# A change to a kernel

A Trainium2 kernel in Tile for eight cores. Each change is traced through the code before it is run; then its result is given, and at the end why.

## The inputs

From the reference program:

~~~python
D_MODEL = 1024
BATCH = 1
SEQ = 256
DEPTH = 1
HG_HEADS = 4
HG_DK = 128
HG_DV = 128
HG_KEY_WIDTH = HG_HEADS * HG_DK
HG_WIDTH = HG_HEADS * HG_DV
HG_CHUNK = 64
MB_HEADS = 8
MB_DH = 64
MB_WIDTH = MB_HEADS * MB_DH
MB_BLOCK = 256
MB_TOPK = 3
MB_QCHUNK = 16
REL_BUCKETS = 32
REL_MAX_DIST = 128
N_GROUPS = 4
EXPERTS_PER_GROUP = 8
N_EXPERTS = N_GROUPS * EXPERTS_PER_GROUP
TOP_K = 2
EXPERT_HIDDEN = 512
MOE_BLOCK = 128
DN_ALPHA = (2.0 * DEPTH) ** 0.25
DN_BETA = (8.0 * DEPTH) ** -0.25
NORM_EPS = 1e-5
IN_SIZES = (HG_KEY_WIDTH, HG_KEY_WIDTH, HG_WIDTH, HG_WIDTH, MB_WIDTH, MB_WIDTH, MB_WIDTH, D_MODEL, D_MODEL)
IN_COLS = sum(IN_SIZES)
kernel_name = 'hybrid_hgrn2_moba_hmoe_block'
_drawn_inputs = setup_float32
def setup_float32(seed: int = 0) -> dict:
    key = jax.random.key(0)
    ks = jax.random.split(key, 20)
    f32 = jnp.float32
    L = DEPTH
    def normal(k, shape, std):
        return jax.random.normal(k, shape, f32) * std
    col_scale = jnp.concatenate([jnp.full((n,), s, f32) for n, s in
                                 zip(IN_SIZES, (1.0, 1.0, DN_BETA, 1.0, 1.0, 1.0, DN_BETA, 1.0, 1.0))])
    return {
        'x': normal(ks[0], (BATCH, SEQ, D_MODEL), 1.0),
        'w_in': normal(ks[1], (L, D_MODEL, IN_COLS), D_MODEL ** -0.5) * col_scale,
        'b_in': normal(ks[2], (L, IN_COLS), 0.02),
        'lb_logits': normal(ks[3], (L + 1, HG_KEY_WIDTH), 0.5),
        'hg_norm_g': 1.0 + normal(ks[4], (L, HG_WIDTH), 0.1),
        'rel_bias': normal(ks[5], (REL_BUCKETS, MB_HEADS), 0.5),
        'w_proj_a': normal(ks[6], (L, HG_WIDTH, D_MODEL), DN_BETA * HG_WIDTH ** -0.5),
        'w_proj_b': normal(ks[7], (L, MB_WIDTH, D_MODEL), DN_BETA * MB_WIDTH ** -0.5),
        'w_out': normal(ks[8], (L, D_MODEL, D_MODEL), DN_BETA * D_MODEL ** -0.5),
        'ln1_g': 1.0 + normal(ks[9], (L, D_MODEL), 0.1),
        'ln1_b': normal(ks[10], (L, D_MODEL), 0.02),
        'w_group': normal(ks[11], (L, D_MODEL, N_GROUPS), D_MODEL ** -0.5),
        'b_group': normal(ks[12], (L, N_GROUPS), 0.01),
        'w_expert': normal(ks[13], (L, D_MODEL, N_EXPERTS), D_MODEL ** -0.5),
        'b_expert': normal(ks[14], (L, N_EXPERTS), 0.01),
        'w_gate_up': normal(ks[15], (L, N_EXPERTS, D_MODEL, 2 * EXPERT_HIDDEN), D_MODEL ** -0.5),
        'w_down': normal(ks[16], (L, N_EXPERTS, EXPERT_HIDDEN, D_MODEL), DN_BETA * EXPERT_HIDDEN ** -0.5),
        'ln2_g': 1.0 + normal(ks[17], (L, D_MODEL), 0.1),
        'ln2_b': normal(ks[18], (L, D_MODEL), 0.02),
    }
def setup_float32(seed=0):
    import zlib
    import numpy as np
    out = dict(_drawn_inputs(seed))
    spreads = {}
    factors = {'b_in': 4.448,
     'lb_logits': 6.653,
     'hg_norm_g': 3.82,
     'rel_bias': 4.593,
     'b_group': 15.424,
     'b_expert': 22.48,
     'ln2_b': 2.925}
    for name, (base, spread) in spreads.items():
        noise = np.random.default_rng([zlib.crc32(name.encode()), seed]).standard_normal(out[name].shape)
        drawn = base * np.exp(spread * noise) if base else spread * noise
        out[name] = __import__('jax').numpy.asarray(drawn.astype(out[name].dtype))
    for name, factor in factors.items():
        out[name] = (out[name] * factor).astype(out[name].dtype)
    return out
def setup_inputs():
    return {k: jnp.asarray(v).astype(jnp.bfloat16) for k, v in setup_float32(0).items()}
~~~

## The kernel

This version passes the check below. Parts that the changes do not touch are left out, as marked.

~~~python
import contextlib
import math
import ml_dtypes
import numpy as np
import concourse.bass as bass
from concourse import mybir
BF = mybir.dt.bfloat16
F32 = mybir.dt.float32
ALU = mybir.AluOpType
ACTF = mybir.ActivationFunctionType
AX = mybir.AxisListType
ALPHA = 2.0 ** 0.25
EPS = 1e-5
LEVELS = (64, 32, 16, 8, 4, 2, 1)
CAP = 64
DEPTH = 4
N0, N1, N2, N3 = 2, 7, 5, 6
N4 = 48 - N0 - N1 - N2 - N3
GROUPS = [list(range(8))]
def input_shard_spec():
    A = ("core_a", "core_b", "hbm")
    return {
        "w_gate_up": (None, A, None, None),
        "w_down": (None, A, None, None),
        "w_out": (None, A, None),
        "w_proj_a": (None, None, A),
        "w_proj_b": (None, None, A),
    }
def _bucket(d):
    if d < 16:
        return d
    v = np.float32(np.log(np.float32(d) / np.float32(16))) / np.float32(math.log(128 / 16)) * np.float32(16)
    return min(16 + int(np.float32(v)), 31)
def _tables():
    cols, off = [], {}
    def put(name, arr):
        off[name] = sum(c.shape[1] for c in cols)
        cols.append(arr.reshape(128, -1).astype(np.float32))
    mk = np.zeros((32, 6, 32))
    for l, h in enumerate(LEVELS[2:]):
        for s in range(32):
            for t in range(32):
                if s // (2 * h) == t // (2 * h) and s % (2 * h) < h <= t % (2 * h):
                    mk[s, l, t] = 1
    mk[:, 5, :] = np.eye(32)
    put("mask", np.tile(mk.reshape(32, 192), (4, 1)))
    sel = np.zeros((128, 2, 2, 16))
# ... lines 48 to 56 left out
    put("seltok", st)
    oh = np.zeros((128, 384))
    for i in range(384):
        if i >= 128:
            oh[_bucket(i - 128), i] = 1
        else:
            oh[32, i] = -1e30
    put("oh", oh[:, ::-1])
    rw = np.zeros((128, 128))
    for m in range(128):
        rw[m // 16, m] = 1
    put("rows", rw)
    return np.concatenate(cols, 1).astype(ml_dtypes.bfloat16), off
def kernel(tc, ins, outs):
    nc = tc.nc
    out = outs[0]
    V, S, G, T, Q = nc.vector, nc.scalar, nc.gpsimd, nc.tensor, nc.sync
    tab, off = _tables()
    NT = tab.shape[1]
    tab_d = nc.inline_tensor(tab, name="k_tab")
    SYNC = mybir.DependencyInfo(mybir.DependencyClass.Sync, mybir.DependencyReason.DATA)
    def dep(a, b, why):
        tc.add_manual_dep(a.ins, b.ins.name, SYNC, reason=why)
    with (
        tc.tile_pool(name="w", bufs=1) as wp,
        tc.tile_pool(name="s", bufs=1) as sp,
        tc.tile_pool(name="ps", bufs=8, space=bass.MemoryType.PSUM) as pp,
        tc.tile_pool(name="dr", bufs=1, space=bass.MemoryType.DRAM) as dp,
    ):
        def sb(name, shape, dt=F32, tag=None):
            return sp.tile(shape, dt, name=name, tag=tag or name)
        def psf(name):
            return pp.tile([128, 512], F32, name=name, tag="ps")
        def psb(name):
            return pp.tile([128, 1024], BF, name=name, tag="ps")
        with contextlib.ExitStack() as ctx:
# ... lines 93 to 103 left out
            def xchg(k, dst, src, **kw):
                inc = cc.remote_dma_broadcast_einops(dst, src, remote_sem=se[k], **kw)
                cc.wait_inc(se[k], inc, acquire=[dst])
            S.preload_act_table_set("natural_log_exp_and_others")
            x = sb("x", [128, 2, 1024], BF)
            cst = sb("cst", [128, NT], BF)
            wi = wp.tile([128, 8, 960], BF, name="wi")
            bi = sb("bi", [1, 960], BF)
            ones = sb("ones", [128, 512], BF)
            xsrc = ins["x"][0].rearrange("(a p) d -> p a d", p=128)
            win = ins["w_in"][0]
            loads = []
            def paced(o, i, lag=3):
                c = Q.dma_start(out=o, in_=i)
                if len(loads) >= lag:
                    dep(c, loads[-lag], "keep the queues short")
                loads.append(c)
            def load_t(eng, name, w):
                eng.dma_start(out=cst[:, off[name] : off[name] + w], in_=tab_d[:, off[name] : off[name] + w])
            pq = nc.sync.partition_id()
            for a in range(2):
                S.dma_start(out=x[:, a], in_=xsrc[:, a])
            tms = sb("tms", [128, 128])
            G.iota(tms[:], pattern=[[1, 128]], base=0, channel_multiplier=-1, allow_small_or_imprecise_dtypes=True)
            V.memset(ones[:], 1.0)
            ident = sb("ident", [128, 128], BF)
            V.tensor_scalar(ident[:], tms[:], 0.0, None, ALU.is_equal)
            ident = ident[:]
            mown = sb("mown", [128, 8, 128], BF)
            V.tensor_scalar(mown[:, 7], tms[:], 0.0, None, ALU.is_ge)
            for l, h in enumerate(LEVELS):
                c_ = mown[:, 7].rearrange("p (n w) -> p n w", w=2 * h)
                V.tensor_tensor(out=mown[:, l].rearrange("p (n w) -> p n w", w=2 * h), in0=c_, in1=c_[:, :, h - 1 : h].broadcast_to([128, 64 // h, 2 * h]), op=ALU.not_equal)
            mprev = sb("mprev", [128, 128], BF)
            ltri = sb("ltri", [128, 128], BF)
            pv = nc.vector.partition_id()
            head = pq // 2
            hv = pv // 2
            segs, pos = {}, 0
            for name, base, n in (
                ("i", 1024 + head * 128, 128), ("f", 512 + head * 128, 128), ("g", 1536 + head * 128, 128),
                ("q", head * 128, 128), ("v", 3072 + pq * 64, 64), ("mq", 2048 + pq * 64, 64),
                ("mk", 2560 + pq * 64, 64), ("ga", 3584 + pq * 128, 128), ("gb", 4608 + pq * 128, 128),
            ):
                segs[name] = (pos, n, base)
                pos += n
            boff = {"q": 0, "f": 128, "i": 256, "g": 384, "mq": 512, "mk": 576, "v": 640, "ga": 704, "gb": 832}
            def load_w(name):
                p0, n, base = segs[name]
                paced(wi[:, :, p0 : p0 + n], win[:, bass.ds(base, n)].rearrange("(k p) n -> p k n", p=128))
            wgu = wp.tile([128, 4, 8, 1024], BF, name="wgu")
            rows = wgu[0:1, 3].rearrange("o k n -> o (k n)")
            lbr, ngr_, bir = rows[:, 0:1024], rows[:, 1024:1536], rows[:, 1536:7168]
            rbf = sb("rbf", [33, 8], BF)
            G.memset(rbf[:], 1.0)
            G.dma_start(out=lbr.rearrange("o (s n) -> o s n", s=2), in_=ins["lb_logits"][:, :].unsqueeze(0))
            G.dma_start(out=bir, in_=ins["b_in"][0:1, :])
            G.dma_start(out=rbf[0:32, :], in_=ins["rel_bias"][:, :])
            G.dma_start(out=cst[0:33, off["oh"] : off["oh"] + 512], in_=tab_d[0:33, off["oh"] : off["oh"] + 512])
            G.dma_start(out=ngr_, in_=ins["hg_norm_g"][0:1, :])
            load_w("f")
            G.tensor_scalar(mprev[:], tms[:], 0.0, None, ALU.is_lt)
            G.tensor_scalar(ltri[:], tms[:], 0.0, None, ALU.is_gt)
            load_w("q")
            Asb = sb("Asb", [128, 128], BF)
            G.memset(Asb[:], 0.0)
            nhalf = sb("nhalf", [128, 1])
            G.memset(nhalf[:], -0.5)
            epsr = sb("epsr", [128, 2])
            G.memset(epsr[:, 0:1], 0.0)
            G.memset(epsr[:, 1:2], EPS)
            par = sb("par", [128, 2])
            G.iota(par[:], pattern=[[1, 2]], base=0, channel_multiplier=0, allow_small_or_imprecise_dtypes=True)
            load_w("mq")
            load_w("mk")
            load_w("i")
            load_w("v")
# ... lines 181 to 183 left out
            wpa = wp.tile([128, 4, 128], BF, name="wpa")
            wpb = wp.tile([128, 4, 128], BF, name="wpb")
            wo = wp.tile([128, 1024], BF, name="wo")
            paced(wpa[:], ins["w_proj_a"][0].rearrange("(h p) n -> p h n", p=128))
            paced(wpb[:], ins["w_proj_b"][0].rearrange("(p j) n -> p j n", j=4))
            paced(wo[:], ins["w_out"][0])
            wd = wp.tile([128, 4, 4, 1024], BF, name="wd")
            chunks, parts = [], []
            for e in range(4):
                gu = ins["w_gate_up"][0, e].rearrange("(k p) n -> p k n", p=128)
                dn = ins["w_down"][0, e].rearrange("(k p) n -> p k n", p=128)
                for c in range(8):
                    parts.append((wgu[:, e, c], gu[:, c]))
                for c in range(4):
                    parts.append((wd[:, e, c], dn[:, c]))
            def stream(n, after=None):
                for i in range(n):
                    o, s_ = parts[len(chunks)]
                    c = Q.dma_start(out=o, in_=s_)
                    if i == 0 and after is not None:
                        dep(c, after, "leave the queues to the exchange")
                    prev = (loads + chunks)[-DEPTH]
                    dep(c, prev, "pace the weight stream")
                    chunks.append(c)
            stream(N0)
            jf = sb("jf", [128, 1])
            def warm(n):
                pw = psf("pwm")
                for _ in range(n):
                    T.matmul(pw[:], lhsT=ones[:, 0:128], rhs=ones[:], start=True, stop=True)
            warm(4)
            xT = sb("xT", [128, 8, 256], BF)
            for a in range(2):
                for kh in range(2):
                    pt_ = psb("xtp")
                    for k in range(4):
                        kk_ = 4 * kh + k
                        T.transpose(pt_[:, k * 128 : (k + 1) * 128], x[:, a, kk_ * 128 : (kk_ + 1) * 128], ident)
                    eng = V.tensor_copy if kh == 0 else S.copy
                    eng(xT[:, 4 * kh : 4 * kh + 4, a * 128 : (a + 1) * 128], pt_[:, 0:512].rearrange("p (k t) -> p k t", k=4))
            lbd = sb("lbd1", [1, 2, 128])
            l0 = lbr[:, bass.ds(hv * 128, 128)]
            l1 = lbr[:, bass.ds(hv * 128 + 512, 128)]
            V.tensor_tensor(out=lbd[:, 0], in0=l1, in1=l0, op=ALU.subtract)
            V.tensor_tensor(out=lbd[:, 1], in0=l0, in1=l1, op=ALU.subtract)
            V.tensor_scalar(lbd[:], lbd[:], 40.0, None, ALU.min)
            for b0, r0, n_, w_, d_ in ((0, 0, 4, 128, hv * 128), (512, 2048, 3, 64, pv * 64), (704, 3584, 2, 128, pv * 128)):
                src_ = bir[:, r0 : r0 + n_ * (512 if r0 < 3584 else 1024)].rearrange("o (s n) -> o s n", s=n_)
                V.tensor_copy(bi[0:1, b0 : b0 + n_ * w_].rearrange("o (s n) -> o s n", s=n_), src_[:, :, bass.ds(d_, w_)])
            xO = sb("xO", [128, 8, 128], BF)
            V.tensor_copy(xO[:], xT[:, :, bass.ds((pv % 2) * 128, 128)])
            V.tensor_copy(jf[:], par[:, bass.ds(pv % 2, 1)])
            rbt = sb("rbt", [33, 1], BF)
            V.tensor_copy(rbt[:], rbf[:, bass.ds(pv, 1)])
            ngr = sb("ngr", [1, 128], BF)
            V.tensor_copy(ngr[:], ngr_[:, bass.ds(hv * 128, 128)])
            def proj_tok(o, lhs, name):
                p0, n, _ = segs[name]
                for k in range(8):
                    T.matmul(o, lhsT=lhs[:, k], rhs=wi[:, k, p0 : p0 + n], start=(k == 0), stop=False)
                T.matmul(o, lhsT=ones[0:1, 0:128], rhs=bi[0:1, boff[name] : boff[name] + n], start=False, stop=True)
            def proj_col(o, rhs, name, ntok):
                p0, n, _ = segs[name]
                for k in range(8):
                    T.matmul(o, lhsT=wi[:, k, p0 : p0 + n], rhs=rhs[:, k], start=(k == 0), stop=False)
                T.matmul(o, lhsT=bi[0:1, boff[name] : boff[name] + n], rhs=ones[0:1, 0:ntok], start=False, stop=True)
            x0 = xT[:, :, 0:128]
            x1_ = xT[:, :, 128:256]
            def b2(ap, n):
                return ap.unsqueeze(1).broadcast_to([ap.shape[0], n, ap.shape[1]])
            def fl(ap):
                return ap.rearrange("p a b -> p (a b)")
            BIGE = float(2.0**62)
            S.activation(lbd[:], lbd[:], ACTF.Exp)
            S.activation(lbd[:], lbd[:], ACTF.Ln, bias=1.0)
            S.activation(lbd[:], lbd[:], ACTF.Exp, scale=-1.0)
            onef = sb("onef", [1, 128])
            G.memset(onef[:], 1.0)
            warm(2)
            pf = psf("pf")
            proj_tok(pf[:, 128:256], x0, "f")
            proj_tok(pf[:, 0:128], xO, "f")
            ef = sb("ef", [128, 2, 128])
            S.activation(fl(ef[:]), pf[:, 0:256], ACTF.Exp, scale=-1.0)
            V.tensor_scalar(ef[:], ef[:], BIGE, None, ALU.min)
            plb = psf("plb")
            T.matmul(plb[:, 0:256], lhsT=onef[:], rhs=fl(lbd[:]), start=True, stop=True)
            lb_ = plb[:, 0:128]
            oml = sb("oml", [128, 128])
            L1 = sb("L1", [128, 2, 128])
            L2 = sb("L2", [128, 2, 128])
            tl = sb("tl", [128, 2, 128])
            V.tensor_tensor(out=tl[:], in0=ef[:], in1=b2(lb_, 2), op=ALU.mult)
            S.activation(L1[:], ef[:], ACTF.Ln, bias=1.0)
            S.copy(oml[:], plb[:, 128:256])
            S.activation(L2[:], tl[:], ACTF.Ln, bias=1.0)
            pqt = psf("pqt")
            proj_col(pqt[:, 0:128], xO, "q", 128)
            ohp = psf("ohp")
            o_ = off["oh"]
            T.matmul(ohp[:, 0:384], lhsT=rbt[:].broadcast_to([33, 128]), rhs=cst[0:33, o_ : o_ + 384], start=True, stop=True)
            wrow = sb("wrow", [128, 384], BF)
            V.tensor_copy(wrow[:], ohp[:, 0:384])
            png = psf("png")
            T.matmul(png[:, 0:128], lhsT=ones[0:1, 0:128], rhs=ngr[:], start=True, stop=True)
            load_t(G, "mask", 192 + 64 + 128)
            tb = sb("tb", [128, 256], BF)
            w0 = wrow[0:1, :]
            G.dma_start(out=tb[:], in_=bass.AP(w0.tensor, w0.offset + 127, [[384, 1], [-1, 128], [1, 256]]))
            lf = sb("lf", [128, 2, 128])
            lhi = sb("lhi", [128, 2, 128], BF)
            llo = sb("llo", [128, 2, 128], BF)
            V.tensor_tensor(out=lf[:], in0=L2[:], in1=L1[:], op=ALU.subtract)
            V.tensor_copy(lhi[:], lf[:])
            V.tensor_tensor(out=llo[:], in0=lf[:], in1=lhi[:], op=ALU.subtract)
            rf = sb("rf", [128, 2, 128])
            S.activation(rf[:], L1[:], ACTF.Exp, scale=-1.0)
            G.tensor_tensor(out=ef[:], in0=ef[:], in1=b2(oml[:], 2), op=ALU.mult)
            xs = sb("xs", [128, 256], BF)
            xr4 = ins["x"][0].rearrange("(a s p) (q f) -> s a q p f", a=2, s=8, q=4)
            lnr = sb("lnr", [8, 4, 256], BF)
            pg_ = nc.gpsimd.partition_id()
            for a in range(2):
                G.dma_start(out=xs[64 * a : 64 * a + 64, :], in_=xr4[bass.ds(pg_, 1), a][0])
            for n, nm_ in enumerate(("ln1_g", "ln1_b", "ln2_g", "ln2_b")):
                ap0 = ins[nm_][0:1, :]
                G.dma_start(out=lnr[:, n, :], in_=bass.AP(ap0.tensor, ap0.offset, [[0, 2], [256, 4], [1, 256]]))
            wr = sb("wr", [128, 4, 2, 36], BF)
            wrg = sb("wrg", [128, 4, 2, 4], BF)
            wre = sb("wre", [128, 4, 2, 32], BF)
            G.dma_start(out=wrg[:].rearrange("p q h e -> p q (h e)"), in_=ins["w_group"][0].rearrange("(q p h) e -> p q (h e)", q=4, h=2))
            G.dma_start(out=wre[:].rearrange("p q h e -> p q (h e)"), in_=ins["w_expert"][0].rearrange("(q p h) e -> p q (h e)", q=4, h=2))
            br = sb("br", [1, 36], BF)
            G.dma_start(out=br[:, 0:4], in_=ins["b_group"][0:1, :])
            G.dma_start(out=br[:, 4:36], in_=ins["b_expert"][0:1, :])
            seltok = sb("seltok", [128, 128])
            G.tensor_copy(seltok[:], cst[:, off["seltok"] : off["seltok"] + 128])
            G.tensor_copy(wr[:, :, :, 0:4], wrg[:])
            G.tensor_copy(wr[:, :, :, 4:36], wre[:])
            iota = sb("iota", [128, CAP])
            G.iota(iota[:], pattern=[[1, CAP]], base=-1000, channel_multiplier=0, allow_small_or_imprecise_dtypes=True)
            eq = sb("eq", [128, 128])
            S.activation(eq[:], pqt[:, 0:128], ACTF.Exp, scale=-1.0)
            V.tensor_scalar(eq[:], eq[:], BIGE, None, ALU.min)
            S.activation(eq[:], eq[:], ACTF.Ln, bias=1.0)
            S.activation(eq[:], eq[:], ACTF.Exp, scale=-1.0)
# ... lines 330 to 332 left out
            V.tensor_tensor(out=qT[:], in0=pqt[:, 0:128], in1=eq[:], op=ALU.mult)
            pm = psf("pm")
            proj_col(pm[0:64, 0:256], xT, "mq", 256)
            E = sb("E", [128, 9, 128], BF)
            QE = sb("QE", [128, 8, 128], BF)
            KE = sb("KE", [128, 7, 128], BF)
            for hlf in (1, 0):
                pe = psf("pe")
                for src, st in ((lhi, True), (llo, False)):
                    T.matmul(pe[:], lhsT=src[:, 0], rhs=fl(mown[:, 4 * hlf : 4 * hlf + 4]), start=st, stop=not st)
                S.activation(fl(E[:, 4 * hlf : 4 * hlf + 4]), pe[:], ACTF.Exp)
                if hlf:
                    pk = psb("pk")
                    for a in range(2):
                        T.transpose(pk[:, a * 128 : (a + 1) * 128], kb[:, a], ident)
                    kT = sb("kT", [128, 2, 128], BF)
                    V.tensor_copy(fl(kT[:]), pk[:, 0:256])
            pe = psf("pe")
            for src, st in ((lhi, True), (llo, False)):
                T.matmul(pe[:, 0:128], lhsT=src[:, 1], rhs=mprev[:], start=st, stop=not st)
            S.activation(E[:, 8], pe[:, 0:128], ACTF.Exp)
            proj_col(pm[0:64, 256:512], xT, "mk", 256)
            V.tensor_tensor(out=QE[:, 4:8], in0=E[:, 4:8], in1=b2(qT[:], 4), op=ALU.mult)
            V.tensor_tensor(out=KE[:, 4:7], in0=E[:, 4:7], in1=b2(kT[:, 0], 3), op=ALU.mult)
            V.tensor_tensor(out=QE[:, 0:4], in0=E[:, 0:4], in1=b2(qT[:], 4), op=ALU.mult)
            V.tensor_tensor(out=KE[:, 0:4], in0=E[:, 0:4], in1=b2(kT[:, 0], 4), op=ALU.mult)
            KP = sb("KP", [128, 128], BF)
            V.tensor_tensor(out=KP[:], in0=E[:, 8], in1=kT[:, 1], op=ALU.mult)
            mq = sb("mq", [64, 256], BF)
            mk = sb("mk", [64, 256], BF)
            S.mul(mq[:], pm[0:64, 0:256], 0.125)
            S.copy(mk[:], pm[0:64, 256:512])
            pS = psf("pS")
            for b in range(4):
                sl = slice(32 * b, 32 * b + 32)
                for l in range(6):
                    kl = KE[:, 2 + l, sl] if l < 5 else kT[:, 0, sl]
                    ql = QE[:, 2 + l, sl] if l < 5 else qT[:, sl]
                    T.matmul(pS[sl, l * 32 : l * 32 + 32], lhsT=kl, rhs=ql, start=True, stop=True, tile_position=(0, 32 * b))
            pA = psf("pA")
            T.matmul(pA[:, 0:128], lhsT=KP[:], rhs=QE[:, 7], start=True, stop=True)
            T.matmul(pA[0:64, 192:256], lhsT=KE[:, 0, 0:64], rhs=QE[:, 0, 64:128], start=True, stop=True)
            T.matmul(pA[0:32, 160:192], lhsT=KE[:, 1, 0:32], rhs=QE[:, 1, 32:64], start=True, stop=True)
            T.matmul(pA[64:96, 224:256], lhsT=KE[:, 1, 64:96], rhs=QE[:, 1, 96:128], start=True, stop=True)
            pi = psf("pi")
            proj_tok(pi[:, 0:128], xO, "i")
            proj_tok(pi[:, 128:256], x0, "i")
            pz = psf("pz")
            T.matmul(pz[:, 0:128], lhsT=mq[:, 0:128], rhs=mk[:, 0:128], start=True, stop=False)
            T.matmul(pz[:, 0:128], lhsT=ident, rhs=tb[:, 128:256], start=False, stop=True)
            T.matmul(pz[:, 128:384], lhsT=mq[:, 128:256], rhs=mk[:], start=True, stop=False)
            T.matmul(pz[:, 128:384], lhsT=ident, rhs=tb[:], start=False, stop=True)
            Sm = sb("Sm", [128, 6, 32])
            V.tensor_tensor(out=fl(Sm[:]), in0=pS[:, 0:192], in1=cst[:, off["mask"] : off["mask"] + 192], op=ALU.mult)
            AsT = sb("AsT", [128, 32], BF)
            with nc.allow_low_precision("one nonzero term per sum"):
                V.tensor_reduce(out=AsT[:], in_=Sm[:].rearrange("p a b -> p b a"), axis=AX.X, op=ALU.add)
            nm = sb("nm", [128, 2])
            V.tensor_reduce(out=nm[:, 0:1], in_=pz[:, 0:128], axis=AX.X, op=ALU.max, negate=True)
            V.tensor_reduce(out=nm[:, 1:2], in_=pz[:, 128:384], axis=AX.X, op=ALU.max, negate=True)
            APv = sb("APv", [128, 128], BF)
            S.mul(APv[:], pA[:, 0:128], jf[:])
            S.copy(Asb[0:64, 64:128], pA[0:64, 192:256])
            S.copy(Asb[0:32, 32:64], pA[0:32, 160:192])
            S.copy(Asb[64:96, 96:128], pA[64:96, 224:256])
            for b in range(4):
                sl = slice(32 * b, 32 * b + 32)
                S.copy(Asb[sl, sl], AsT[sl])
            vi = sb("vi", [128, 2, 128], BF)
            S.copy(fl(vi[:]), pi[:, 0:256])
            pg = psf("pg")
            proj_tok(pg[:, 0:128], xO, "g")
            eg = sb("eg", [128, 128])
            S.activation(eg[:], pg[:, 0:128], ACTF.Exp, scale=-1.0)
            V.tensor_scalar(eg[:], eg[:], BIGE, None, ALU.min)
            S.activation(eg[:], eg[:], ACTF.Ln, bias=1.0)
            S.activation(eg[:], eg[:], ACTF.Exp, scale=-1.0)
            pb = sb("pb", [128, 384], BF)
            rsum = sb("rsum", [128, 2])
            S.activation(pb[:, 0:128], pz[:, 0:128], ACTF.Exp, bias=nm[:, 0:1], accum_out=rsum[:, 0:1])
            S.activation(pb[:, 128:384], pz[:, 128:384], ACTF.Exp, bias=nm[:, 1:2], accum_out=rsum[:, 1:2])
            po = psf("po")
            T.matmul(po[:, 0:128], lhsT=APv[:], rhs=vi[:, 1], start=True, stop=False)
            T.matmul(po[:, 0:128], lhsT=Asb[:], rhs=vi[:, 0], start=False, stop=True)
            junk = sb("junk", [128, 128])
            ss = sb("ss", [128, 1])
            S.activation(junk[:], po[:, 0:128], ACTF.Square, accum_out=ss[:])
            rr = sb("rr", [128, 2])
            V.reciprocal(rr[:], rsum[:])
            V.tensor_scalar(pb[:, 0:128], pb[:, 0:128], rr[:, 0:1], None, ALU.mult)
            V.tensor_scalar(pb[:, 128:384], pb[:, 128:384], rr[:, 1:2], None, ALU.mult)
            rs_ = sb("rs_", [128, 1])
            V.tensor_scalar(ss[:], ss[:], 128 * EPS, None, ALU.add)
            G.tensor_tensor(out=rs_[:], in0=ss[:], in1=nhalf[:], op=ALU.pow)
            pv_ = psf("pv")
            proj_tok(pv_[:, 0:64], x0, "v")
            proj_tok(pv_[:, 64:128], x1_, "v")
# ... lines 430 to 434 left out
            on = sb("on", [128, 128], BF)
            V.scalar_tensor_tensor(out=on[:], in0=po[:, 0:128], scalar=rs_[:], in1=gg[:], op0=ALU.mult, op1=ALU.mult)
            def tanh_half(o, i):
                S.activation(o, i, ACTF.Tanh, scale=0.5)
            sg = []
            def gate(nmg):
                pgt = psf("pgt")
                proj_col(pgt[:, 0:256], xT, nmg, 256)
                t = sb("sg_" + nmg, [128, 256])
                tanh_half(t[:], pgt[:, 0:256])
                sg.append(t)
            ppt = psb("ppt")
            for c in range(3):
                T.transpose(ppt[:, c * 128 : (c + 1) * 128], pb[:, c * 128 : (c + 1) * 128], ident)
            pT = sb("pT", [128, 384], BF)
            V.tensor_copy(pT[:], ppt[:, 0:384])
            pmo = psf("pmo")
            T.matmul(pmo[0:64, 0:128], lhsT=mv[:, 0], rhs=pT[:, 0:128], start=True, stop=True)
            T.matmul(pmo[0:64, 128:256], lhsT=mv[:, 0], rhs=pT[:, 128:256], start=True, stop=False)
            T.matmul(pmo[0:64, 128:256], lhsT=mv[:, 1], rhs=pT[:, 256:384], start=False, stop=True)
            mo_ = sb("mo_", [64, 256], BF)
            mo_i = V.tensor_copy(mo_[:], pmo[0:64, 0:256])
            pot = psb("pot")
            T.transpose(pot[:, 0:128], on[:], ident)
            hg = sb("hg", [128, 128], BF)
            hg_i = V.tensor_copy(hg[:], pot[:, 0:128])
# ... lines 461 to 467 left out
            for h in range(2):
                plr = psf("plr")
                T.matmul(plr[:], lhsT=cst[0:8, off["rows"] : off["rows"] + 128], rhs=lnr[:, 2 * h : 2 * h + 2].rearrange("p a b -> p (a b)"), start=True, stop=True)
                V.tensor_copy(lnp[:, 2 * h : 2 * h + 2].rearrange("p a b -> p (a b)"), plr[:])
            xa = sb("xa", [128, 256], F32, "tl")
# ... lines 473 to 475 left out
            def ln(n, a, src, hi, lo):
                h = slice(64 * a, 64 * a + 64)
                ps = psf("pl")
                T.matmul(ps[h, 0:256], lhsT=ident[:, h], rhs=hi, start=True, stop=False, tile_position=(0, 64 * a), skip_group_check=True)
                T.matmul(ps[h, 0:256], lhsT=ident[:, h], rhs=lo, start=False, stop=False, tile_position=(0, 64 * a), skip_group_check=True)
                for qh in range(2):
                    for ql in range(2):
                        c0 = (2 * qh + ql) * 256
                        b0 = 64 * a + 32 * qh
                        T.matmul(ps[b0 : b0 + 32, 0:256], lhsT=cst[:, off["sel"] + 32 * ql : off["sel"] + 32 * ql + 32],
                                 rhs=src[:, a, c0 : c0 + 256], start=False, stop=(ql == 1), tile_position=(0, b0), skip_group_check=True)
                v = ps[h, 0:256]
                if n not in lns:
                    lns[n] = [sb("ln%d%s" % (n, c), [128, w], F32, t_) for c, w, t_ in (("q", 1, None), ("s", 1, None), ("m", 4, None), ("j", 256, "lnjk"), ("d", 256, "lnjd"))]
                sq, sm_, mv_, jk, jd = lns[n]
                S.activation(jk[h], v, ACTF.Square, accum_out=sq[h])
# ... lines 492 to 501 left out
            xchg(0, hgA[:], hg[:], repeat="R p f -> S p R f")
            G.tensor_scalar(xa[:], xs[:], ALPHA, None, ALU.mult)
            G.tensor_copy(xah[:], xa[:])
            G.tensor_tensor(out=xal[:], in0=xa[:], in1=xah[:], op=ALU.subtract)
# ... lines 506 to 518 left out
            for a in range(2):
                for hf in range(2):
# ... lines 521 to 525 left out
                    else:
                        V.tensor_scalar(o_p1, po2[:], 0.5, None, ALU.mult)
                xchg((2, 7)[a], p1r[:, a], p1[:, a * 1024 : a * 1024 + 1024], rearrange="R (S p) f -> S (R p) f")
            stream(N2, po2_i)
# ... lines 530 to 541 left out
            for hf in range(2):
                T.transpose(px[:, hf * 128 : hf * 128 + 128], x1b[:].rearrange("p (t h) -> p h t", h=2)[:, hf], ident)
            xt1 = sb("xt1", [128, 4, 2, 2, 16], BF)
            S.copy(xt1[:], px[:, 0:256].rearrange("p (h a q t) -> p q h a t", h=2, a=2, q=4))
            plg = psf("plg")
            for q in range(4):
                for hf in range(2):
                    T.matmul(plg[0:32, 0:36], lhsT=xt1[:, q, hf].rearrange("p a t -> p (a t)"), rhs=wr[:, q, hf], start=(q == 0 and hf == 0), stop=False)
            T.matmul(plg[0:32, 0:36], lhsT=ones[0:1, 0:32], rhs=br[:], start=False, stop=True)
            lg = plg[0:32, 0:36]
            warm(8)
            rt = sb("rt", [32, 8])
            V.tensor_reduce(out=rt[:, 1:2], in_=lg[:, 0:4], axis=AX.X, op=ALU.max, negate=True)
            ge = sb("ge", [32, 4])
            S.activation(ge[:], lg[:, 0:4], ACTF.Exp, bias=rt[:, 1:2], accum_out=rt[:, 2:3])
            gm = sb("gm", [32, 4])
            V.tensor_scalar(gm[:], lg[:, 0:4], rt[:, 1:2], 0.0, ALU.add, ALU.is_lt)
            em = sb("em", [32, 4, 8])
            V.scalar_tensor_tensor(out=em[:], in0=gm[:].unsqueeze(2).broadcast_to([32, 4, 8]), scalar=-1e30, in1=lg[:, 4:36].rearrange("p (g e) -> p g e", g=4), op0=ALU.mult, op1=ALU.add)
            m8 = sb("m8", [32, 8])
            emf = em[:].rearrange("p g e -> p (g e)")
            V.max(out=m8[:], in_=emf)
            V.tensor_scalar(rt[:, 3:4], m8[:, 0:1], -1.0, None, ALU.mult)
            ee = sb("ee", [32, 32])
            S.activation(ee[:], emf, ACTF.Exp, bias=rt[:, 3:4])
# ... lines 567 to 569 left out
            V.reciprocal(rt[:, 6:7], rt[:, 5:6])
            cw_i = V.tensor_scalar(cw[:], nu[:], rt[:, 6:7], None, ALU.mult)
            xchg(4, cA[:], cw[:], repeat="R (a p) e -> S (R p) a e", sizes={"p": 16})
            xc = sb("xc", [128, 256], F32, "rf")
            G.tensor_scalar(xc[:], x1f[:], ALPHA, None, ALU.mult)
            xch = sb("xch", [128, 256], BF)
            xcl = sb("xcl", [128, 256], BF)
# ... lines 577 to 580 left out
            cm = sb("cm", [128, 2, 4])
            V.tensor_copy(cm[:], cA[:, :, bass.ds(pv * 4, 4)])
            slb = sb("slb", [128, 8], BF)
            cmf = cm[:].rearrange("p a e -> p (a e)")
            V.tensor_scalar(slb[:], cmf, 0.0, None, ALU.is_gt)
            pp_ = psf("pp_")
            lt = ltri[:]
            T.matmul(pp_[:, 0:4], lhsT=lt, rhs=slb[:, 0:4], start=True, stop=True)
            T.matmul(pp_[:, 4:8], lhsT=lt, rhs=slb[:, 4:8], start=True, stop=False)
# ... lines 590 to 592 left out
            P = sb("P", [128, 8, CAP], BF)
            V.tensor_tensor(out=P[:], in0=iota[:].unsqueeze(1).broadcast_to([128, 8, CAP]), in1=pos_[:].unsqueeze(2).broadcast_to([128, 8, CAP]), op=ALU.is_equal)
            PW = sb("PW", [128, 8, CAP], BF, "E")
# ... lines 596 to 615 left out
            def gate_up(e):
                pgu = psf("pgu")
                for m in range(8):
                    for k in range(8):
                        T.matmul(pgu[:, m * 64 : m * 64 + 64], lhsT=wgu[:, e, k, m * 128 : m * 128 + 128], rhs=xg[:, k, e * 64 : e * 64 + 64], start=(k == 0), stop=(k == 7))
                sl = sb("sl%d" % e, [128, 256], F32, ("lbd", "lbB", "L1", "L2")[e])
                S.activation(sl[:], pgu[:, 0:256], ACTF.Silu)
                V.tensor_tensor(out=ht[:, e].rearrange("p a b -> p (a b)"), in0=pgu[:, 256:512], in1=sl[:], op=ALU.mult)
            def down(py, e, hf):
                b0 = 64 * (e % 2)
                for kt in range(4):
                    T.matmul(py[b0 : b0 + 64, :], lhsT=ht[:, e, kt], rhs=wd[:, e, kt, hf * 512 : hf * 512 + 512], start=(kt == 0), stop=(kt == 3), tile_position=(0, b0))
            def ycopy(py, sh, hf):
                eng = S.copy if hf == 0 else V.tensor_copy
                eng(ysb[:, sh, hf * 512 : hf * 512 + 512], py[:])
# ... lines 631 to 666 left out
~~~

## The check

Each version is built for the chip and then run in the instruction-level simulator with its race detector on. The run must end, and the outputs must be finite and agree with the reference within bounds. A version can fail by a data race, a semaphore race, a deadlock, NaN or inf, wrong values, a read of memory that it has not written, or a refusal by the build. The simulator fills memory that was never written with NaN and refuses most reads of bytes that still belong to an earlier tile. Tile gives a tile its slot at its first write; tiles of one tag take their slots in the order in which the code first writes them, while other ready work may be reordered; a deadlock over slots is found when the kernel is built.

## Change 1, to the kernel above

~~~diff
--- before.py
+++ after.py
@@ -120,9 +120,19 @@
                 loads.append(c)
             def load_t(eng, name, w):
                 eng.dma_start(out=cst[:, off[name] : off[name] + w], in_=tab_d[:, off[name] : off[name] + w])
+            wgu = wp.tile([128, 4, 8, 1024], BF, name="wgu")
+            rows = wgu[0:1, 3].rearrange("o k n -> o (k n)")
+            lbr, ngr_, bir = rows[:, 0:1024], rows[:, 1024:1536], rows[:, 1536:7168]
+            rbf = sb("rbf", [33, 8], BF)
+            G.memset(rbf[:], 1.0)
+            S.dma_start(out=x[:, 0], in_=xsrc[:, 0])
+            Q.dma_start(out=lbr.rearrange("o (s n) -> o s n", s=2), in_=ins["lb_logits"][:, :].unsqueeze(0))
+            S.dma_start(out=x[:, 1], in_=xsrc[:, 1])
+            Q.dma_start(out=bir, in_=ins["b_in"][0:1, :])
             pq = nc.sync.partition_id()
-            for a in range(2):
-                S.dma_start(out=x[:, a], in_=xsrc[:, a])
+            S.dma_start(out=rbf[0:32, :], in_=ins["rel_bias"][:, :])
+            S.dma_start(out=cst[0:33, off["oh"] : off["oh"] + 512], in_=tab_d[0:33, off["oh"] : off["oh"] + 512])
+            S.dma_start(out=ngr_, in_=ins["hg_norm_g"][0:1, :])
             tms = sb("tms", [128, 128])
             G.iota(tms[:], pattern=[[1, 128]], base=0, channel_multiplier=-1, allow_small_or_imprecise_dtypes=True)
             V.memset(ones[:], 1.0)
@@ -134,11 +144,13 @@
             for l, h in enumerate(LEVELS):
                 c_ = mown[:, 7].rearrange("p (n w) -> p n w", w=2 * h)
                 V.tensor_tensor(out=mown[:, l].rearrange("p (n w) -> p n w", w=2 * h), in0=c_, in1=c_[:, :, h - 1 : h].broadcast_to([128, 64 // h, 2 * h]), op=ALU.not_equal)
+            pv = nc.vector.partition_id()
+            hv = pv // 2
             mprev = sb("mprev", [128, 128], BF)
             ltri = sb("ltri", [128, 128], BF)
-            pv = nc.vector.partition_id()
+            V.tensor_scalar(mprev[:], tms[:], 0.0, None, ALU.is_lt)
+            V.tensor_scalar(ltri[:], tms[:], 0.0, None, ALU.is_gt)
             head = pq // 2
-            hv = pv // 2
             segs, pos = {}, 0
             for name, base, n in (
                 ("i", 1024 + head * 128, 128), ("f", 512 + head * 128, 128), ("g", 1536 + head * 128, 128),
@@ -151,20 +163,20 @@
             def load_w(name):
                 p0, n, base = segs[name]
                 paced(wi[:, :, p0 : p0 + n], win[:, bass.ds(base, n)].rearrange("(k p) n -> p k n", p=128))
-            wgu = wp.tile([128, 4, 8, 1024], BF, name="wgu")
-            rows = wgu[0:1, 3].rearrange("o k n -> o (k n)")
-            lbr, ngr_, bir = rows[:, 0:1024], rows[:, 1024:1536], rows[:, 1536:7168]
-            rbf = sb("rbf", [33, 8], BF)
-            G.memset(rbf[:], 1.0)
-            G.dma_start(out=lbr.rearrange("o (s n) -> o s n", s=2), in_=ins["lb_logits"][:, :].unsqueeze(0))
-            G.dma_start(out=bir, in_=ins["b_in"][0:1, :])
-            G.dma_start(out=rbf[0:32, :], in_=ins["rel_bias"][:, :])
-            G.dma_start(out=cst[0:33, off["oh"] : off["oh"] + 512], in_=tab_d[0:33, off["oh"] : off["oh"] + 512])
-            G.dma_start(out=ngr_, in_=ins["hg_norm_g"][0:1, :])
             load_w("f")
-            G.tensor_scalar(mprev[:], tms[:], 0.0, None, ALU.is_lt)
-            G.tensor_scalar(ltri[:], tms[:], 0.0, None, ALU.is_gt)
             load_w("q")
+            lnr = sb("lnr", [8, 4, 256], BF)
+            for n, nm_ in enumerate(("ln1_g", "ln1_b", "ln2_g", "ln2_b")):
+                ap0 = ins[nm_][0:1, :]
+                G.dma_start(out=lnr[:, n, :], in_=bass.AP(ap0.tensor, ap0.offset, [[0, 2], [256, 4], [1, 256]]))
+            wr = sb("wr", [128, 4, 2, 36], BF)
+            wrg = sb("wrg", [128, 4, 2, 4], BF)
+            wre = sb("wre", [128, 4, 2, 32], BF)
+            G.dma_start(out=wrg[:].rearrange("p q h e -> p q (h e)"), in_=ins["w_group"][0].rearrange("(q p h) e -> p q (h e)", q=4, h=2))
+            G.dma_start(out=wre[:].rearrange("p q h e -> p q (h e)"), in_=ins["w_expert"][0].rearrange("(q p h) e -> p q (h e)", q=4, h=2))
+            br = sb("br", [1, 36], BF)
+            G.dma_start(out=br[:, 0:4], in_=ins["b_group"][0:1, :])
+            G.dma_start(out=br[:, 4:36], in_=ins["b_expert"][0:1, :])
             Asb = sb("Asb", [128, 128], BF)
             G.memset(Asb[:], 0.0)
             nhalf = sb("nhalf", [128, 1])
@@ -221,6 +233,8 @@
                         T.transpose(pt_[:, k * 128 : (k + 1) * 128], x[:, a, kk_ * 128 : (kk_ + 1) * 128], ident)
                     eng = V.tensor_copy if kh == 0 else S.copy
                     eng(xT[:, 4 * kh : 4 * kh + 4, a * 128 : (a + 1) * 128], pt_[:, 0:512].rearrange("p (k t) -> p k t", k=4))
+            xO = sb("xO", [128, 8, 128], BF)
+            V.tensor_copy(xO[:], xT[:, :, bass.ds((pv % 2) * 128, 128)])
             lbd = sb("lbd1", [1, 2, 128])
             l0 = lbr[:, bass.ds(hv * 128, 128)]
             l1 = lbr[:, bass.ds(hv * 128 + 512, 128)]
@@ -230,8 +244,6 @@
             for b0, r0, n_, w_, d_ in ((0, 0, 4, 128, hv * 128), (512, 2048, 3, 64, pv * 64), (704, 3584, 2, 128, pv * 128)):
                 src_ = bir[:, r0 : r0 + n_ * (512 if r0 < 3584 else 1024)].rearrange("o (s n) -> o s n", s=n_)
                 V.tensor_copy(bi[0:1, b0 : b0 + n_ * w_].rearrange("o (s n) -> o s n", s=n_), src_[:, :, bass.ds(d_, w_)])
-            xO = sb("xO", [128, 8, 128], BF)
-            V.tensor_copy(xO[:], xT[:, :, bass.ds((pv % 2) * 128, 128)])
             V.tensor_copy(jf[:], par[:, bass.ds(pv % 2, 1)])
             rbt = sb("rbt", [33, 1], BF)
             V.tensor_copy(rbt[:], rbf[:, bass.ds(pv, 1)])
@@ -254,6 +266,15 @@
             def fl(ap):
                 return ap.rearrange("p a b -> p (a b)")
             BIGE = float(2.0**62)
+            ohp = psf("ohp")
+            o_ = off["oh"]
+            T.matmul(ohp[:, 0:384], lhsT=rbt[:].broadcast_to([33, 128]), rhs=cst[0:33, o_ : o_ + 384], start=True, stop=True)
+            wrow = sb("wrow", [128, 384], BF)
+            V.tensor_copy(wrow[:], ohp[:, 0:384])
+            load_t(G, "mask", 192 + 64 + 128)
+            tb = sb("tb", [128, 256], BF)
+            w0 = wrow[0:1, :]
+            G.dma_start(out=tb[:], in_=bass.AP(w0.tensor, w0.offset + 127, [[384, 1], [-1, 128], [1, 256]]))
             S.activation(lbd[:], lbd[:], ACTF.Exp)
             S.activation(lbd[:], lbd[:], ACTF.Ln, bias=1.0)
             S.activation(lbd[:], lbd[:], ACTF.Exp, scale=-1.0)
@@ -279,17 +300,8 @@
             S.activation(L2[:], tl[:], ACTF.Ln, bias=1.0)
             pqt = psf("pqt")
             proj_col(pqt[:, 0:128], xO, "q", 128)
-            ohp = psf("ohp")
-            o_ = off["oh"]
-            T.matmul(ohp[:, 0:384], lhsT=rbt[:].broadcast_to([33, 128]), rhs=cst[0:33, o_ : o_ + 384], start=True, stop=True)
-            wrow = sb("wrow", [128, 384], BF)
-            V.tensor_copy(wrow[:], ohp[:, 0:384])
             png = psf("png")
             T.matmul(png[:, 0:128], lhsT=ones[0:1, 0:128], rhs=ngr[:], start=True, stop=True)
-            load_t(G, "mask", 192 + 64 + 128)
-            tb = sb("tb", [128, 256], BF)
-            w0 = wrow[0:1, :]
-            G.dma_start(out=tb[:], in_=bass.AP(w0.tensor, w0.offset + 127, [[384, 1], [-1, 128], [1, 256]]))
             lf = sb("lf", [128, 2, 128])
             lhi = sb("lhi", [128, 2, 128], BF)
             llo = sb("llo", [128, 2, 128], BF)
@@ -301,21 +313,9 @@
             G.tensor_tensor(out=ef[:], in0=ef[:], in1=b2(oml[:], 2), op=ALU.mult)
             xs = sb("xs", [128, 256], BF)
             xr4 = ins["x"][0].rearrange("(a s p) (q f) -> s a q p f", a=2, s=8, q=4)
-            lnr = sb("lnr", [8, 4, 256], BF)
             pg_ = nc.gpsimd.partition_id()
             for a in range(2):
                 G.dma_start(out=xs[64 * a : 64 * a + 64, :], in_=xr4[bass.ds(pg_, 1), a][0])
-            for n, nm_ in enumerate(("ln1_g", "ln1_b", "ln2_g", "ln2_b")):
-                ap0 = ins[nm_][0:1, :]
-                G.dma_start(out=lnr[:, n, :], in_=bass.AP(ap0.tensor, ap0.offset, [[0, 2], [256, 4], [1, 256]]))
-            wr = sb("wr", [128, 4, 2, 36], BF)
-            wrg = sb("wrg", [128, 4, 2, 4], BF)
-            wre = sb("wre", [128, 4, 2, 32], BF)
-            G.dma_start(out=wrg[:].rearrange("p q h e -> p q (h e)"), in_=ins["w_group"][0].rearrange("(q p h) e -> p q (h e)", q=4, h=2))
-            G.dma_start(out=wre[:].rearrange("p q h e -> p q (h e)"), in_=ins["w_expert"][0].rearrange("(q p h) e -> p q (h e)", q=4, h=2))
-            br = sb("br", [1, 36], BF)
-            G.dma_start(out=br[:, 0:4], in_=ins["b_group"][0:1, :])
-            G.dma_start(out=br[:, 4:36], in_=ins["b_expert"][0:1, :])
             seltok = sb("seltok", [128, 128])
             G.tensor_copy(seltok[:], cst[:, off["seltok"] : off["seltok"] + 128])
             G.tensor_copy(wr[:, :, :, 0:4], wrg[:])
@@ -351,7 +351,6 @@
             for src, st in ((lhi, True), (llo, False)):
                 T.matmul(pe[:, 0:128], lhsT=src[:, 1], rhs=mprev[:], start=st, stop=not st)
             S.activation(E[:, 8], pe[:, 0:128], ACTF.Exp)
-            proj_col(pm[0:64, 256:512], xT, "mk", 256)
             V.tensor_tensor(out=QE[:, 4:8], in0=E[:, 4:8], in1=b2(qT[:], 4), op=ALU.mult)
             V.tensor_tensor(out=KE[:, 4:7], in0=E[:, 4:7], in1=b2(kT[:, 0], 3), op=ALU.mult)
             V.tensor_tensor(out=QE[:, 0:4], in0=E[:, 0:4], in1=b2(qT[:], 4), op=ALU.mult)
@@ -361,7 +360,6 @@
             mq = sb("mq", [64, 256], BF)
             mk = sb("mk", [64, 256], BF)
             S.mul(mq[:], pm[0:64, 0:256], 0.125)
-            S.copy(mk[:], pm[0:64, 256:512])
             pS = psf("pS")
             for b in range(4):
                 sl = slice(32 * b, 32 * b + 32)
@@ -374,6 +372,7 @@
             T.matmul(pA[0:64, 192:256], lhsT=KE[:, 0, 0:64], rhs=QE[:, 0, 64:128], start=True, stop=True)
             T.matmul(pA[0:32, 160:192], lhsT=KE[:, 1, 0:32], rhs=QE[:, 1, 32:64], start=True, stop=True)
             T.matmul(pA[64:96, 224:256], lhsT=KE[:, 1, 64:96], rhs=QE[:, 1, 96:128], start=True, stop=True)
+            proj_col(pm[0:64, 256:512], xT, "mk", 256)
             pi = psf("pi")
             proj_tok(pi[:, 0:128], xO, "i")
             proj_tok(pi[:, 128:256], x0, "i")
@@ -398,6 +397,7 @@
             for b in range(4):
                 sl = slice(32 * b, 32 * b + 32)
                 S.copy(Asb[sl, sl], AsT[sl])
+            S.copy(mk[:], pm[0:64, 256:512])
             vi = sb("vi", [128, 2, 128], BF)
             S.copy(fl(vi[:]), pi[:, 0:256])
             pg = psf("pg")
~~~

### Trace

**1. Hunks in diff order.**
- Hunk 1: `wgu`, `rows`, `lbr`, `ngr_`, `bir`, `rbf` are defined early. `lbr` and `bir` load on Q; `x`, the `rel_bias` rows of `rbf`, the `oh` columns of `cst` and `ngr_` load on S.
- Hunk 2: `pv` and `hv` come earlier; `mprev` and `ltri` go from G to V.
- Hunk 3: the old loads are removed; loads of `lnr`, `wrg`, `wre`, `br` move up on G.
- Hunks 4 and 5: the `xO` copy moves ahead of the `lbd` and `bi` copies.
- Hunks 6 and 7: `ohp`, `wrow`, the table load and `tb` move ahead of the `pf` projection.
- Hunk 8: the old places of `lnr`, `wr`, `br` are removed.
- Hunks 9 to 11: `proj_col(pm[0:64, 256:512], xT, "mk", 256)` moves from before the `QE` products to after the last `pA` matmul, and `S.copy(mk[:], ...)` leaves its place after `S.mul(mq[:], ...)`.
- Hunk 12: `S.copy(mk[:], pm[0:64, 256:512])` reappears after the loop of `S.copy(Asb[sl, sl], AsT[sl])`.

**2. Hunk 1: are the early loads into legal, written-before-read places?** `rows` is partition 0 of `wgu[:, 3]`, 8*1024 = 8192 elements. `lbr` takes 0..1023, `ngr_` 1024..1535, `bir` 1536..7167, which is 5632 elements. `IN_COLS` is 4*512 + 3*512 + 2*1024 = 5632, so `bir` fits exactly and the three ranges are disjoint. The readers `l0`, `l1`, `src_` and the `ngr` copy all remain below in the code. The later weight chunks into `wgu[:, 3]` are written after those readers, and Tile orders a write after earlier reads of the same bytes. The queues change from SWDGE to HWDGE; none of these DMAs casts (bf16 on both sides), so HWDGE is legal for them. `G.memset(rbf[:], 1.0)` still precedes the DMA into rows 0..31, as a tracked write after write, leaving row 32 at 1.0. Nothing fails here.

**3. Hunk 2: operands of the two moved masks.** `tms` is written by `G.iota` in the lines above, and `V.tensor_scalar(mprev[:], tms[:], 0.0, None, ALU.is_lt)` is SBUF to SBUF, fp32 in and bf16 out, of the same form as the `ident` line on V. `mprev` is first read in the third `pe` matmul and `ltri` in the `pp_` matmul, both far below. `hv` uses `pv` from the line directly above it, and `pq` is defined in hunk 1 before `head = pq // 2`.

**4. Hunk 3: names used by the moved G loads.** `lnr`, `wr`, `wrg`, `wre` and `br` are now created before use: `G.tensor_copy(wr[:, :, :, 0:4], wrg[:])` comes after. The source patterns are unchanged; `[[0, 2], [256, 4], [1, 256]]` has 2*4 = 8 rows of 256 for `lnr[:, n, :]`. The tags are their own names with one slot each, so an earlier first write takes no slot from another tile.

**5. Hunks 4 to 7: does the `ohp` block find its operands?** `rbt` is written by `V.tensor_copy(rbt[:], rbf[:, bass.ds(pv, 1)])`, printed before the `BIGE` line where the block now stands. `cst[0:33, o_ : o_ + 384]` is loaded in hunk 1. `wrow` is copied from `ohp` before the `tb` DMA reads it. That read starts at element 127, with an element step of -1 from row to row: row 127 begins at 0 and row 0 ends at 127 + 255 = 382, inside 384. The mask load writes `cst` columns before `seltok` and `Sm` read them. `ohp` now takes a `ps` slot ahead of `pf`; its only reader is the `wrow` copy, whose inputs need neither `pf` nor a later slot. So no slot cycle closes here. `xO` reads `xT`, which all four transposition copies have written by that line.

**6. Hunks 9 and 11: does the late `mk` projection damage the left half of `pm`?** `pm[0:64, 0:256]` holds the finished `mq` projection. The first matmul of the moved group has `start=True`, which by the Trainium skill's PSUM page clears the written-bits of the bank on the written quadrants but not the data. The `mq` group is closed, so nothing further accumulates there. `S.mul(mq[:], pm[0:64, 0:256], 0.125)` reads the same bank on another engine; it now precedes the `mk` matmuls in the code, and Tile serialises same-bank pairs of two engines. This part holds.

**7. Slots while `pm` lives longer.** From `pm` the printed `ps` tiles are `pm`, `pe`, `pk`, `pe`, `pe`, `pS`, `pA`, `pi`: eight. `pz` is a ninth, and a `pe` is free once its `Exp` has read it. Slots come from a free pool, so `pz` need not wait for `pm`. The lines between `eq` and `qT` are left out, but do not touch this count of printed tiles after `pm`.

**8. Hunks 10 and 12: who writes `mk` before its first read?** The code order after the change is:
- `S.mul(mq[:], pm[0:64, 0:256], 0.125)`
- `pS` and `pA` matmuls
- `proj_col(pm[0:64, 256:512], xT, "mk", 256)`
- `pi` matmuls
- `T.matmul(pz[:, 0:128], lhsT=mq[:, 0:128], rhs=mk[:, 0:128], start=True, stop=False)`
- `T.matmul(pz[:, 128:384], lhsT=mq[:, 128:256], rhs=mk[:], start=True, stop=False)`
- `Sm`, `AsT`, `nm`, `APv`, the `Asb` copies
- `S.copy(mk[:], pm[0:64, 256:512])`

Does another line write `mk` earlier? `mk = sb("mk", [64, 256], BF)` only names the tile; its tag is `mk`, used by this tile alone in the printed lines. The `"mk"` passed to `proj_col` selects a weight segment and its output is `pm`, not the tile. The only write to the tile is the copy, and it now stands below both `pz` groups.

**9. Can the scheduler put the copy first anyway?** Dependencies are taken from the order in which instructions are traced. For `mk` the matmul is a reader with no earlier writer, and the copy is a write after that read. The tracked edge therefore runs from matmul to copy, the opposite of what the dataflow needs. Reordering ready work cannot reverse it. All 128 columns of the first group and all 256 of the second are read from bytes nobody has written, on 64 partitions, on every core.

**10. In what shape is this met?** The tile gets its slot at its first write, so at the time of the `pz` matmul `mk` has neither content nor, by that rule, a slot. If the matmul reaches the simulator, it reads unwritten SBUF; NaN in `pz`, `nm` and `pb` would only follow from that. A builder might instead stop on a tile used before it has a slot, but no printed line settles that. Either way the defect is the read before the write.

**11. Weighing.** The early loads, mask moves, `ohp` move and the bank sharing in `pm` all close. One fault remains and is certain on every schedule: `pz` reads `mk` before `S.copy(mk[:], ...)`. The forecast is a failure by a read of memory never written, with a build-time stop as the smaller alternative.

Verdict before the run: it reads memory that it has not written, or goes out of bounds (chance of passing: 2 in 100).

### Result

The version read memory that it had not written, or went out of bounds.

~~~text
concourse.bass_interp.WorkerFailure: Worker process crashed during simulation: 1 (exit code 1), 2 (exit code 1), 3 (exit code 1), 4 (exit code 1), 5 (exit code 1), 6 (exit code 1), 7 (exit code 1), 8 (exit code 1)
Worker 1 raised RuntimeError: Attempt to read data for sbuf tensor mk_365 (id: 68) accessed memory that's uninitialized
(The other workers' errors are in this exception's `raised`, and on stderr.)
~~~

## Trying a fix

Steps 8 and 9 found this fault. The message's tensor mk_365 is the tile `mk` of shape [64, 256], which the `pz` matmuls read before `S.copy(mk[:], pm[0:64, 256:512])` writes it. A repair has to put that copy after the moved projection and before `pz`.

~~~diff
--- before.py
+++ after.py
@@ -374,4 +374,5 @@
             T.matmul(pA[64:96, 224:256], lhsT=KE[:, 1, 64:96], rhs=QE[:, 1, 96:128], start=True, stop=True)
             proj_col(pm[0:64, 256:512], xT, "mk", 256)
+            S.copy(mk[:], pm[0:64, 256:512])
             pi = psf("pi")
             proj_tok(pi[:, 0:128], xO, "i")
@@ -398,5 +399,4 @@
                 sl = slice(32 * b, 32 * b + 32)
                 S.copy(Asb[sl, sl], AsT[sl])
-            S.copy(mk[:], pm[0:64, 256:512])
             vi = sb("vi", [128, 2, 128], BF)
             S.copy(fl(vi[:]), pi[:, 0:256])
~~~

The copy now follows the eight `mk` matmuls and the bias matmul and precedes both `pz` groups, so all 256 columns are written before they are read. The projection stays behind `pA`, as the change intended. No tile or slot is added, and `pm` is released earlier in the code than in the failing version. The remaining risk is a second fault among the early loads or the moved `ohp` block, which the crash may have hidden. Chance of passing: 88 in 100.

The patched version passed the check.

The run confirms that `mk` is now written before both `pz` groups read it, and that no second fault hides behind the first in this check; the patched version was not run on a chip. The patch cures the fault. It gives up the place that hunk 12 chose for the copy, behind the `Asb` copies on the Scalar engine, and keeps the late projection.

## Why change 1 failed

Tile takes dependencies from the order in which accesses are traced, as its tracking of RAW and WAR has it, so a write traced below a read can only be made to wait for that read. Before the change `S.copy(mk[:], ...)` stood directly after `S.mul(mq[:], ...)`, above both `pz` groups. A chip would be harmed too: by the code's order the scores would be formed from whatever those SBUF bytes held (not run).

The trace in hindsight. The forecast was right. Step 8 decided it, by listing the writers of `mk` in code order, and step 9 showed that reordering cannot reverse the edge; both hold. Step 7 set the lines left out between `eq` and `qT` aside. Its slot claim is borne out, since a deadlock over slots is found when the kernel is built, and the failing version was built with `pz` traced before the copy that is the last printed reader of `pm`. The result settles step 10's doubt: the program was built and the simulator refused the read. The patched version passed with the early loads, the mask moves, the `ohp` move and the late `mk` projection in place, which agrees with steps 2 to 6.

To carry over. When a change moves a write downward or a read upward, list the readers of the bytes written and check that each reader that needs the value still stands below the write, since Tile takes its dependencies from the order in which the code accesses the tile.
